# A change to a kernel

A Trainium2 kernel in raw Bass. Each change is traced through the code before it is run; then its result is given, and at the end why.

## The inputs

From the reference program:

~~~python
D_MODEL = 1024
BATCH = 1
SEQ = 512
DEPTH = 1
GRID_W = 64
CTX_LEN = 256
N_HEADS = 16
Q_RANK = 256
KV_RANK = 128
NOPE_DIM = 64
ROPE_DIM = 32
V_DIM = 64
ROPE_THETA = 10000.0
Q_BLOCK = 128
ATTN_SCALE = (NOPE_DIM + ROPE_DIM) ** -0.5
CONV_CH = D_MODEL
CONV_WIDTH = 31
CONV_HALF = CONV_WIDTH // 2
P_HEADS = 8
N_KEYS = 128
N_EXPERTS = N_KEYS * N_KEYS
P_DK = 256
P_TOPK = 16
P_CHUNK = 128
EPS = 1e-6
OFF_Q = 0
OFF_KV = Q_RANK
OFF_CONV = Q_RANK + KV_RANK + ROPE_DIM
OFF_GATE = OFF_CONV + 2 * CONV_CH
N_IN = OFF_GATE + 2 * D_MODEL
DEPTH_2 = 2
N_MIXERS = 2
N_A = (DEPTH_2 + 1) // 2
N_B = DEPTH_2 // 2
A_HEADS = 16
A_QK_DIM = 64
A_V_DIM = 64
A_KV_RANK = 256
IDX_HEADS = 8
IDX_DIM = 64
TOPK_MAX = 256
A_SPLITS = [A_HEADS * A_QK_DIM,
            A_HEADS * A_QK_DIM + A_KV_RANK,
            A_HEADS * A_QK_DIM + A_KV_RANK + IDX_HEADS * IDX_DIM,
            A_HEADS * A_QK_DIM + A_KV_RANK + IDX_HEADS * IDX_DIM + IDX_DIM]
A_IN = A_SPLITS[-1] + IDX_HEADS
def setup_inputs(seed=0):
    out = dict(first_inputs(seed))
    for name, value in second_inputs(seed + 1).items():
        if name != "x":
            out[name + "_2"] = value
    return out
def setup_inputs(seed=0):
    import zlib
    import numpy as np
    out = dict(_drawn_inputs(seed))
    spreads = {}
    factors = {'ctx': 3.555,
     'norm1_g': 5.769,
     'q_norm_g': 8.0,
     'kv_norm_g': 8.0,
     'conv_b': 6.969,
     'conv_ln_g': 5.741,
     'conv_ln_b': 8.0,
     'ada_b_2': 3.517,
     'a_kv_norm_2': 8.0,
     'b_subln_2': 8.0}
    for name, (base, spread) in spreads.items():
        noise = np.random.default_rng([zlib.crc32(name.encode()), seed]).standard_normal(out[name].shape)
        drawn = base * np.exp(spread * noise) if base else spread * noise
        out[name] = __import__('jax').numpy.asarray(drawn.astype(out[name].dtype))
    for name, factor in factors.items():
        out[name] = (out[name] * factor).astype(out[name].dtype)
    return out
~~~

## The kernel

This version passes the check below. Parts that the changes do not touch are left out, as marked.

~~~python
from contextlib import ExitStack
import numpy as np
import concourse.bass as bass
from concourse import mybir
F32 = mybir.dt.float32
F32R = mybir.dt.float32r
U32 = mybir.dt.uint32
ACT = mybir.ActivationFunctionType
ALU = mybir.AluOpType
AX = mybir.AxisListType
P = 128
D = 1024
KC = D // P
T = 512
# ... lines 15 to 18 left out
PAIRS = HEADS // 2
NOPE, ROPE, VD = 64, 32, 64
QK = NOPE + ROPE
CONV_W = 31
HALF_W = CONV_W // 2
# ... lines 24 to 38 left out
SCALE1 = float(QK) ** -0.5
SCALE2 = 64.0 ** -0.5
IW_SCALE = float(IDX_H) ** -0.5 * 64.0 ** -0.5
# ... lines 42 to 45 left out
RING = 4
AHEAD = 3
BLOCKS = 8 * PAIRS
EARLY_CONV = 5 * (CONV_W + 1)
R_IN = 0
R_CONV = 1
R_GATE = R_CONV + 4
R_MLA = R_GATE + 4
R_WO = R_MLA + 2
R_PW = R_WO + 2
R_OUT = R_PW + 2
R_PQ = R_OUT + 2
R_UP = R_PQ + 10
R_G = R_UP + 6
R_F = R_G + GI + 1
R_DSA_IN = R_F + 45
R_DSA = R_DSA_IN + 2
R_AWO = R_DSA + 4
R_MLP1 = R_AWO + 2
R_DIFF = R_MLP1 + 16
R_BWO = R_DIFF + 6
R_MLP2 = R_BWO + 2
ROUNDS = R_MLP2 + 16
CHUNK_ROUNDS = NK // RING
EARLY = 13 + GI
LATE = CHUNK_ROUNDS - EARLY
CHUNKS = RING * CHUNK_ROUNDS
FUSED = RING * LATE
LAG = 2
STEPS = FUSED + CHUNKS
MOD_UP = 16
MODX_N = 32 + 96
MLA_MODS = 24
WO_MODS = MLA_MODS + 8
LATE_MODS = WO_MODS + 16
OUT_MODS = WO_MODS + 24
MLP_MODS = OUT_MODS + 16
MOD_TWOS = (MLP_MODS - OUT_MODS) // 2
_cols = {}
_at = 0
for _name, _n in [("c", 8 * 4), ("b_mod", 48), ("ada_b", 96), ("norm1_g", 8), ("norm2_g", 8),
                  ("q_norm_g", 2), ("kv_norm_g", 1), ("conv_w", 8 * CONV_W), ("conv_b", 8),
                  ("conv_ln_g", 8), ("conv_ln_b", 8), ("final_g", 8), ("ln_g", 32), ("ln_b", 32),
                  ("a_kv_norm", 2), ("b_subln", 1)]:
    _cols[_name] = _at
# ... lines 91 to 96 stand in the diff
    if _n + LAG < FUSED:
        ORDER.append(("up", _n + LAG))
    ORDER.append(("down", _n))
UP_AT = {n: i for i, (kind, n) in enumerate(ORDER) if kind == "up"}
DOWN_AT = {n: i for i, (kind, n) in enumerate(ORDER) if kind == "down"}
DOT_FUSED = 86
DOT_AT = {**{4 + k * (2 * FUSED - 4) // DOT_FUSED: k for k in range(DOT_FUSED)},
          **{2 * FUSED + k * (STEPS - 2 * FUSED - 4) // (NS - DOT_FUSED): DOT_FUSED + k
             for k in range(NS - DOT_FUSED)}}
DOT_STEP = {k: i for i, k in DOT_AT.items()}
UV_RING = 6
def weigh_step(n):
    return 2 if n < 2 else 2 * n if n < FUSED else max(2 * FUSED - 1, n + 2 * FUSED - FUSED - 2)
WEIGH_AT = {}
for _n in range(CHUNKS):
    WEIGH_AT.setdefault(weigh_step(_n), []).append(_n)
def low_step(n):
    if n == 0:
        return 2
    if n < FUSED - 1:
        return 2 * n + 1
    return weigh_step(n) if n <= FUSED else n + FUSED - 1
LOW_AT = {}
for _n in range(CHUNKS):
    LOW_AT.setdefault(low_step(_n), []).append(_n)
def build(nc, w_all, w_mods, w_modr, c_rows, x_t, ctx_t, pack, trig, trig_q, sub_keys, rel_bias, bias_hot, b_lambda, w_uv, out):
    gates_dram = nc.dram_tensor("gates_scratch", [16, P, T], F32).ap()
    peer_gate_dram = nc.dram_tensor("peer_gate_scratch", [P, CHUNK_ROUNDS, GB, P], F32).ap()
    act_dram = nc.dram_tensor("act_scratch", [EARLY, P, RING, ND], F32).ap()
    bias_row_dram = nc.dram_tensor("bias_row_scratch", [HEADS, P, BIAS_Z], F32)
    bias_rows = bias_row_dram.ap()
    crow_dram = nc.dram_tensor("crow_scratch", [1, D], F32)
    with ExitStack() as ctx:
        def sem(name):
            return ctx.enter_context(nc.semaphore(name))
        base = (nc.sbuf_base + 127) // 128 * 128
        def at(kb, name, shape, dt=F32):
            return nc.alloc_sbuf_tensor_at(name, shape, dt, offset=base + int(kb * 1024))
        raw = [at(4 * j, f"raw{j}", [P, 8, P]) for j in range(RING)]
        w_hi = [at(16 + 4 * j, f"w_hi{j}", [P, 8, P], F32R) for j in range(RING)]
        w_lo = [at(32 + 4 * j, f"w_lo{j}", [P, 8, P], F32R) for j in range(RING)]
        mod_in = [at(48 + 4 * j, f"mod_in{j}", [P, D]) for j in range(2)]
        mod_late = [at(125.5 + 4 * x, f"mod_late{x}", [P, D]) for x in range(2)]
# ... lines 140 to 142 left out
        RH = at(72, "RH", [P, KC, T], F32R)
        RL = at(88, "RL", [P, KC, T], F32R)
# ... lines 145 to 163 left out
        S = 125.5
        ypad = at(S, "ypad", [P, KC, T + 2 * HALF_W])
# ... lines 166 to 177 left out
        QT = [[at(kb + 2 * m, f"QT{x}_{m}", [P, T]) for m in range(2)] for x, kb in enumerate((S + 39, 107))]
# ... lines 179 to 209 left out
        crow = at(S + 76, "crow", [P, D])
# ... lines 211 to 237 left out
        KVH = at(S, "KVH", [P, 2, T], F32R)
        KVL = at(S + 4, "KVL", [P, 2, T], F32R)
# ... lines 240 to 270 left out
        ps = ctx.enter_context(nc.psum_tensor("ps", [P, 8, T], F32))
        psf = ps[:].rearrange("p b t -> p (b t)")
        def bank(b, n=T):
            return psf[:, b * T:b * T + n]
# ... lines 275 to 286 left out
        crow_in, crow_done = sem("crow_in"), sem("crow_done")
# ... lines 288 to 296 left out
        gate_free = sem("gate_free")
        gate_out = [sem(f"gate_out{j}") for j in range(2)]
        gen_mm, gen_out = sem("gen_mm"), sem("gen_out")
        s_done, max_done, exp_done, tp_done, tp_evac, pv_done, o_hi, o_lo = (
            sem("s_done"), sem("max_done"), sem("exp_done"), sem("tp_done"),
            sem("tp_evac"), sem("pv_done"), sem("o_hi"), sem("o_lo"))
        tap_done = sem("tap_done")
        rot_done = sem("rot_done")
# ... lines 305 to 381 left out
        def pe_pair(pe, r, b, pairs, ready):
            pe_abreast(pe, r, (b, b + 1), pairs, ready)
# ... lines 384 to 388 left out
        def act_squares(act, tl, src, n, w, ready=None):
# ... lines 390 to 403 left out
        def pe_sums(pe, tl, n, w, b=4):
# ... lines 405 to 421 left out
        def pe_sum(pe, tl, k, n, w, b=4, other=False):
# ... lines 423 to 447 left out
        def act_root(act, tl, n, w, e, b=4, folded=False):
# ... lines 449 to 452 left out
            nc.scalar.activation(root[:, 0:w], bank(b, w), ACT.Sqrt, bias=eps[:, e:e + 1],
                                 scale=1.0 / (n * P)).then_inc(root_done, 1)
            tl["root"] += 1
        def dve_rinv(dve, tl, w, inv=rinv):
# ... lines 457 to 460 left out
        def dve_scale(dve, tl, src, k, w, inv=rinv):
# ... lines 462 to 471 left out
        def dve_scaled(dve, tl, src, n, w, hi=None, lo=None, inv=rinv):
# ... lines 473 to 478 left out
        def act_affine(act, tl, n, w, func, a, b, hi=None, dst=None, k0=0):
            for k in range(k0, k0 + n):
                g = tl["f"]
                act.wait_ge(norm_t, tl["t"] + 1)
                if hi is not None:
                    if tl["lo"] >= 2:
                        act.wait_ge(norm_lo, tl["lo"] - 1)
                    nc.scalar.activation(hi(k), t_sb[g % 2][:, 0:w], func, bias=b(k), scale=a(k))
                    nc.scalar.activation(f_sb[g % 2][:, 0:w], t_sb[g % 2][:, 0:w], func, bias=b(k),
                                         scale=a(k)).then_inc(norm_f, 1)
                    tl["lo"] += 1
                else:
                    nc.scalar.activation(dst(k), t_sb[g % 2][:, 0:w], func, bias=b(k),
                                         scale=a(k)).then_inc(norm_f, 1)
                tl["f"] += 1
                tl["t"] += 1
        def pe_means(pe, tl, src, b):
            for k in range(KC):
                ins = fold4(b, src(k), k == 0, k == KC - 1)
            ins.then_inc(sums_done, 1)
# ... lines 499 to 543 left out
        def pe_about(pe, tl, b):
            pe.wait_ge(centred, tl["cen"] + 1)
            unfold4(b, t_sb[0][:, 0:P]).then_inc(sums_done, 1)
# ... lines 547 to 569 left out
        def pe_dense8(pe, r0, pairs, tl, heads=None):
            made, banks = tl["made"], dense_banks[r0]
            if heads is not None:
                pe_pair(pe, r0, 0, pairs, lambda k: pe.wait_ge(heads, k + 1))
# ... lines 574 to 583 left out
            pe_split(pe, r0 + 1, 2, banks[2], pairs, lambda: pe_about(pe, tl, 6))
# ... lines 585 to 601 left out
        def _(sp):
# ... lines 603 to 628 left out
            sp.dma_start(crow[:], bass.AP(c_rows.tensor, 0, [[0, P], [1, D]])).then_inc(crow_in, 16)
# ... lines 630 to 643 left out
            sp.wait_ge(unit_done, RING * R_WO)
# ... lines 645 to 710 left out
        def _(pool):
# ... lines 712 to 717 left out
            g.memset(ypad[:], 0.0)
# ... lines 719 to 819 left out
        def act_sources(act):
# ... lines 821 to 826 left out
            for p in range(PAIRS):
                hi_ahead(act, *unit_at(0, p, 0))
                act.wait_ge(unit_done, unit_count(0, p, 0))
                sc.activation(Qa[:, p, :], bank(4 + p % 2), ACT.Copy, scale=SCALE2).then_inc(A["q_ev"], 1)
# ... lines 831 to 840 left out
        def act_selected(act):
            sc, A = nc.scalar, att[0]
            def exponential(u, m):
                w, x, c = (u % TB + 1) * P, 2 * u + m, (2 * u + m) % 4
                act.wait_ge(A["mx"], x + 1)
                sc.activation(E2[x % 6][:, 0:w], E2[x % 6][:, 0:w], ACT.Exp, bias=nmax[:, c:c + 1], scale=-1.0,
# ... lines 847 to 862 left out
            act.dma_start(crow4[:], bass.AP(crow_dram, 0, [[0, P], [1, D]])).then_inc(crow_in, 16)
# ... lines 864 to 874 left out
        def act_diff(act):
# ... lines 876 to 879 left out
            def query_out(p):
                act.wait_ge(unit_done, unit_count(1, p, 1))
                sc.activation(q2[p % 2][:], bank(2 if p else 3), ACT.Copy, scale=SCALE2).then_inc(A["q_ev"], 1)
# ... lines 883 to 892 left out
            def exponentials(u):
                w, c = (u % TB + 1) * P, 2 * u % 4
                for m in range(2):
                    e = E2[(2 * u + m) % 6][:, 0:w]
                    act.wait_ge(A["mx"], 2 * u + m + 1)
                    sc.activation(e, e, ACT.Exp, bias=nmax[:, c + m:c + m + 1], scale=-1.0,
# ... lines 899 to 910 left out
            def root_out(p):
                act.wait_ge(A["oss"], p + 1)
                sc.activation(root[:], bank(7), ACT.Sqrt, bias=eps[:, 1:2],
                              scale=1.0 / P).then_inc(A["rt"], 1)
            def head_out(p):
# ... lines 916 to 918 left out
                sc.activation(OH[:, p, :], t_sb[0][:], ACT.Copy, scale=lam[:, 5:6])
                sc.activation(f_sb[0][:], t_sb[0][:], ACT.Copy, scale=lam[:, 5:6]).then_inc(A["ort"], 1)
# ... lines 921 to 963 left out
        def act_mlp(act, tl, a, r0):
            sc, L = nc.scalar, mlp
            for i in range(2):
                for n in range(16):
# ... lines 968 to 972 left out
                    if (a, i, n) == (0, 0, 2):
                        act.dma_start(crow3[:], bass.AP(crow_dram, 0, [[0, P], [1, D]])).then_inc(crow_in, 16)
# ... lines 975 to 983 left out
        def _(act):
# ... lines 985 to 988 left out
            sc.activation(cvec[:, :, 0:4], col("c", 0, 32).rearrange("p (a b) -> p a b", a=8),
                          ACT.Silu).then_inc(cvec_done, 1)
# ... lines 991 to 996 left out
            for q in range(4):
                act.wait_ge(mod_ready, q + 1)
                act_affine(act, tl, 2, T, ACT.Identity, lambda k: gain[:, k, 0:1], lambda k: MOD[:, k, 0:1],
                           hi=rhk, k0=2 * q)
                if q == 1:
                    split_hi(act, 0, 2)
                elif q == 2:
                    hi_ahead(act, R_IN, 0)
            act.wait_ge(ctx_in, 16)
            act_terms(act, tl, lambda k: CX[:, k, :], TC)
            for j in range(2):
                act.wait_ge(unit_done, j + 1)
                sc.activation(cqT[:, j, :], bank(j), ACT.Copy).then_inc(in_evac_a, 1)
                hi_ahead(act, R_IN, 1 + j)
            act_root(act, tl, KC, TC, 0, 5)
            act_affine(act, tl, KC, TC, ACT.Identity, lambda k: gain[:, k, 1:2],
                       lambda k: MOD[:, k, 1:2], hi=lambda k: CH[:, k, :])
            act.wait_ge(in_evac_a, 2)
            act_squares(act, tl, lambda k: cqT[:, k, :], 2, T)
            hi_ahead(act, R_IN, 3)
            for n, (lo, w) in enumerate(((0, T), (T, TC))):
                act.wait_ge(ckv_made, n + 1)
                act_squares(act, tl, lambda k: ckvT[:, lo:lo + w], 1, w)
            def keys_affine(lo, w):
                act_affine(act, tl, 1, w, ACT.Identity, lambda k: col("kv_norm_g"), lambda k: 0.0,
                           hi=lambda k: CKH[:, lo:lo + w])
            def glu_gate(i, j):
                act.wait_ge(unit_done, RING * (R_CONV + i) + j + 1)
                if not isinstance(i, int):
                    act.wait_ge(glu_done, 2 * i)
                sc.activation(sig[j // 2][:], bank(j), ACT.Sigmoid).then_inc(sig_done, 1)
            hi_ahead(act, R_CONV, 0)
            act_root(act, tl, 2, T, 0)
            hi_ahead(act, R_CONV, 1)
            act_affine(act, tl, 2, T, ACT.Identity, lambda k: col("q_norm_g", k),
                       lambda k: 0.0, hi=lambda k: CQH[:, k, :])
            act_root(act, tl, 1, T, 0, 7)
            glu_gate(0, 1)
            hi_ahead(act, R_CONV, 2)
            keys_affine(0, T)
            act_root(act, tl, 1, TC, 0, 5)
            hi_ahead(act, R_CONV, 3)
            glu_gate(0, 3)
            keys_affine(T, TC)
            with act.Fori(1, 4) as i:
                for j in range(RING):
                    hi_ahead(act, R_CONV + i, j)
# ... lines 1044 to 1049 stand in the diff
                    act.wait_ge(unit_done, RING * (R_GATE + i) + j + 1)
                    act.wait_ge(gate_out[j % 2], 32 * i + 16 * (j // 2))
# ... lines 1052 to 1061 stand in the diff
                    ins = sc.activation(KT[x][1][0:NOPE, 0:T], psf[NOPE:P, b * T:b * T + T], ACT.Copy)
                elif k == 1:
                    sc.activation(KT[x][0][0:NOPE, T:KEYS], psf[0:NOPE, b * T:b * T + TC], ACT.Copy)
# ... lines 1065 to 1074 stand in the diff
                elif k == 5:
                    ins = sc.activation(VT[:, T:KEYS], bank(b, TC), ACT.Copy)
                elif k == 6:
                    ins = sc.activation(Vk[x][:, 0:4, :].rearrange("p c k -> p (c k)"), bank(b), ACT.Copy)
                else:
                    ins = sc.activation(Vk[x][:, 4:6, :].rearrange("p c k -> p (c k)"), bank(b, TC), ACT.Copy)
                ins.then_inc(gen_out, 1)
            def exponential(t):
                act.wait_ge(max_done, t + 1)
                if t >= 3:
                    act.wait_ge(tp_done, 2 * (t - 2))
                sc.activation(Pm[t % 3][:], bank(2 * (t % 2), KEYS), ACT.Exp, bias=nmax[:, t % 2:t % 2 + 1],
                              accum_out=psum_row[:, t % 16:t % 16 + 1]).then_inc(exp_done, 1)
            def turned(t, x):
                act.wait_ge(tp_done, 2 * t + x + 1)
                if t % 4 == 0 and t:
                    act.wait_ge(pv_done, t // 2 - 1 + x)
                b = t % 4
                sc.activation(PT[:, 3 * x:3 * x + 3, b * P:(b + 1) * P],
                              bank(4 + x, 3 * P).rearrange("p (c k) -> p c k", c=3), ACT.Copy).then_inc(tp_evac, 1)
            def heads_in(p):
                act.wait_ge(pv_done, 4 * p + 4)
                sc.activation(head_in[:], bank(6), ACT.Copy).then_inc(head_step, 1)
# ... lines 1098 to 1108 stand in the diff
                p, n = t // 8, t % 8
                turned(t, 0)
                turned(t, 1)
                if t + 2 < BLOCKS:
                    exponential(t + 2)
                if n == 0 and p:
                    piece_out(p, 7, 7)
                    heads_in(p - 1)
                if n and p + 1 < PAIRS:
                    piece_out(p + 1, n - 1, 7)
                if n == 3:
                    hi_ahead(act, R_MLA + p // RING, p % RING)
                if n == 5 and p:
                    heads_out(p - 1)
            heads_in(PAIRS - 1)
            heads_out(PAIRS - 1)
            act.dma_start(gate_sb[:], gates_dram[0:8].rearrange("k p t -> p k t")).then_inc(gate_in, 16)
            yk = lambda k: ypad[:, k, 0:T]
            tl["cen"] += 1
            centred_y = act_centred(act, tl)
            def swish(k):
                act_affine(act, tl, 2, T, ACT.Silu, lambda k: col("conv_ln_g", k),
                           lambda k: col("conv_ln_b", k), hi=lambda k: VH[:, k, :], k0=k)
            hi_ahead(act, R_WO, 0)
            act_squares(act, tl, lambda k: yk(k), 4, T, centred_y)
            hi_ahead(act, R_WO, 1)
            act_squares(act, tl, lambda k: yk(k + 4), 4, T, centred_y)
            hi_ahead(act, R_WO, 2)
            act_root(act, tl, KC, T, 0, folded=True)
            hi_ahead(act, R_WO, 3)
            swish(0)
            hi_ahead(act, R_WO + 1, 0)
            swish(2)
            act.wait_ge(wo_evac, 4)
            act.dma_start(gate_sb[:, 0:4], gates_dram[8:12].rearrange("k p t -> p k t")).then_inc(gate_in, 16)
            hi_ahead(act, R_WO + 1, 1)
            swish(4)
            hi_ahead(act, R_WO + 1, 2)
            swish(6)
            act.dma_start(SK[:], sub_keys).then_inc(tables_in, 16)
            act.dma_start(crow1[:], bass.AP(c_rows.tensor, D, [[0, P], [1, D]])).then_inc(crow_in, 16)
            hi_ahead(act, R_WO + 1, 3)
            act.wait_ge(wo_evac, 8)
            act.dma_start(gate_sb[:, 4:8], gates_dram[12:16].rearrange("k p t -> p k t")).then_inc(gate_in2, 16)
            for n in range(8):
                hi_ahead(act, R_PW + n // 4, n % 4)
                if n == 1:
                    act.wait_ge(crow_in, 32)
                    sc.activation(crow1[:], crow1[:], ACT.Silu).then_inc(crow_done, 1)
                    act.wait_ge(crow_done, 2)
                    act.dma_start(crow_dram.ap(), crow1[0:1, :]).then_inc(crow_in, 16)
# ... lines 1160 to 1192 left out
            act.wait_ge(crow_in, 48)
# ... lines 1194 to 1215 left out
            sc.activation(ETn[:, 0:ND], ET[2][:, 0:ND], ACT.Copy, scale=-1.0)
            act.drain().then_inc(e_tp, 1)
            act.dma_start(crow2[:], bass.AP(crow_dram, 0, [[0, P], [1, D]])).then_inc(crow_in, 16)
            for c in range(2, RING):
                act_early(R_UP + 5, 11, c)
            def act_hots(i, s):
                at_col = lambda m, y: m[:, bass.ds(i * 64 + (8 * s + 6 + y), 1)]
                for y in range(2):
                    sc.activation(apart[:, 2 * (s % 2) + y, :], iota[:], ACT.Abs, bias=at_col(ET[0], y), scale=-1.0)
                act.drain()
                for y in range(2):
                    ins = sc.activation(A1[s % 4][:, 6 + y, :], apart[:, 2 * (s % 2) + y, :], ACT.Relu, bias=at_col(ET[2], y),
                                        scale=at_col(ETn, y))
# ... lines 1229 to 1265 left out
            def pair_weight(n):
# ... lines 1267 to 1269 left out
                sc.activation(pair_w[:, n:n + 1], pair_a[:, n % 4:n % 4 + 1], ACT.Copy,
                              scale=pair_g[:, n:n + 1]).then_inc(pair_ready, 1)
# ... lines 1272 to 1295 left out
            for n in range(8):
# ... lines 1297 to 1301 left out
                else:
                    sc.activation(iwT[0:IDX_H, :], psf[0:IDX_H, n * T:(n + 1) * T], ACT.Copy,
                                  scale=IW_SCALE).then_inc(ix_evac, 1)
# ... lines 1305 to 1308 left out
            sc.activation(brow[:], psf[0:HEADS, 6 * T:6 * T + BIAS_Z], ACT.Copy).then_inc(bias_mm, 1)
# ... lines 1310 to 1335 left out
        def dve_mod(dve, slot, times, at_col, row=crow):
# ... lines 1337 to 1546 left out
        def dve_selected(dve):
# ... lines 1548 to 1561 left out
            def mod_late_sum(x):
                if x == 0:
                    dve.wait_ge(crow_in, 80)
# ... lines 1565 to 1574 left out
            for u in range(TB * PAIRS):
# ... lines 1576 to 1584 left out
                if u in late_at:
                    mod_late_sum(late_at.index(u))
# ... lines 1587 to 1661 left out
        def dve_mlp(dve, tl, a, r0):
            v, L = nc.vector, mlp
            g0 = 48 * a + 40
            def row_mod():
                n = tl["mod"]
                if n == MLP_MODS:
                    dve.wait_ge(crow_in, 96)
# ... lines 1669 to 1716 left out
        def _(dve):
# ... lines 1718 to 1770 left out
            v.tensor_tensor(t_sb[0][NOPE:QK], ps[NOPE:QK, 3, :], trig_sb[NOPE:QK], ALU.mult)
            v.tensor_tensor(t_sb[1][NOPE:QK], ps[QK:P, 3, :], trig_sb[QK:P], ALU.mult)
            dve.drain()
            for m in range(2):
                v.tensor_tensor(KT[0][m][NOPE:QK, 0:T], t_sb[0][NOPE:QK], t_sb[1][NOPE:QK], ALU.add)
                v.tensor_copy(KT[0][m][NOPE:QK, T:KEYS], ps[NOPE:QK, 6, 0:TC])
            dve.drain().then_inc(in_evac_d, 1)
            def taps(c, lo, hi):
                for t in range(lo, min(hi, CONV_W)):
                    w = pk[:, bass.ds(c * CONV_W + (_cols["conv_w"] + t), 1)]
                    y = ypad[:, c, t:t + T]
                    acc = f_sb[t % 2]
                    if t == 0:
                        dve.wait_ge(tap_done, 32 * c)
                        ins = v.tensor_scalar(acc[:], y, w, pk[:, bass.ds(c + _cols["conv_b"], 1)],
                                              ALU.mult, ALU.add)
                    elif t == 1:
                        ins = v.tensor_scalar(acc[:], y, w, None, ALU.mult)
                    else:
                        dve.wait_ge(tap_done, 32 * c + t - 1)
                        ins = v.scalar_tensor_tensor(acc[:], y, w, acc[:], ALU.mult, ALU.add)
                    ins.then_inc(tap_done, 1)
            def store_conv(c):
                dve.wait_ge(tap_done, 32 * c + CONV_W)
                v.tensor_tensor(ypad[:, c, 0:T], f_sb[0][:], f_sb[1][:], ALU.add).then_inc(tap_done, 1)
            def conv_steps(lo, hi):
                for g in range(lo, hi):
                    c, t = g // (CONV_W + 1), g % (CONV_W + 1)
                    if t == 0:
                        dve.wait_ge(glu_done, c + 1)
                    if t < CONV_W:
                        taps(c, t, t + 1)
                    else:
                        store_conv(c)
            def glu(i, j):
                dve.wait_ge(sig_done, 2 * i + j // 2 + 1)
                v.tensor_tensor(ypad[:, i * 2 + j // 2, HALF_W:HALF_W + T], bank(j - 1),
                                sig[j // 2][:], ALU.mult).then_inc(glu_done, 1)
            def keys_scaled(lo, w):
                dve_scaled(dve, tl, lambda k: ckvT[:, lo:lo + w], 1, w, lambda k: CKH[:, lo:lo + w],
                           lambda k: CKL[:, lo:lo + w])
            lo_ahead(dve, R_CONV, 0)
            dve_rinv(dve, tl, T)
            lo_ahead(dve, R_CONV, 1)
            dve_scaled(dve, tl, lambda k: cqT[:, k, :], 2, T, lambda k: CQH[:, k, :], lambda k: CQL[:, k, :])
            dve_rinv(dve, tl, T)
            glu(0, 1)
            lo_ahead(dve, R_CONV, 2)
            keys_scaled(0, T)
            dve_rinv(dve, tl, TC)
            lo_ahead(dve, R_CONV, 3)
            glu(0, 3)
            keys_scaled(T, TC)
            dve.drain()
            for u in range(28):
                i, j = u // RING, u % RING
                lo_ahead(dve, R_CONV + 1 + i, j)
# ... lines 1828 to 1836 stand in the diff
                    for x in range(2):
                        v.scalar_tensor_tensor(t_sb[x][0:NOPE], ps[NOPE * x:NOPE * x + NOPE, 6, :], SCALE1,
                                               trig2[NOPE * x:NOPE * x + NOPE], ALU.mult, ALU.mult)
                else:
                    dve.wait_ge(gen_out, 8 * p + 3)
                    for x in range(2):
                        v.tensor_tensor(t_sb[x][0:NOPE], turn_in[NOPE * x:NOPE * x + NOPE],
                                        trig2[NOPE * x:NOPE * x + NOPE], ALU.mult)
                dve.drain()
# ... lines 1846 to 1852 stand in the diff
                                negate=True).then_inc(max_done, 1)
            def inverse_sums(p):
                dve.wait_ge(exp_done, 8 * p + 8)
                c = 8 * (p % 2)
                v.reciprocal(rrow[:, c:c + 8], psum_row[:, c:c + 8]).then_inc(head_step, 1)
            def normalised(p):
                dve.wait_ge(head_step, 4 * p + 3)
                v.tensor_tensor(head_sc[:], bank(6), head_in[:], ALU.mult).then_inc(head_step, 1)
            def low_part(p):
                dve.wait_ge(o_hi, p + 1)
                v.tensor_tensor(RL[:, p, :], head_sc[:], RH[:, p, :].bitcast(F32), ALU.subtract).then_inc(o_lo, 1)
            def mla_conv(p, lo, hi):
# ... lines 1865 to 1873 stand in the diff
            for t in range(BLOCKS):
                p, n = t // 8, t % 8
                if t + 2 < BLOCKS:
                    largest(t + 2)
                if n == 3 and p:
                    normalised(p - 1)
                if n in (0, 3, 6):
                    mod_sum(3 * p + n // 3)
                if n == 4 and p + 1 < PAIRS:
                    rotated(p + 1)
                if n == 5:
                    lo_ahead(dve, R_MLA + p // RING, p % RING)
                if n == 7:
                    if p:
                        low_part(p - 1)
                    inverse_sums(p)
                mla_conv(p, sum(taps_at[:n]), sum(taps_at[:n + 1]))
            normalised(PAIRS - 1)
            low_part(PAIRS - 1)
            dve.drain()
            yk = lambda k: ypad[:, k, 0:T]
            vhk = lambda k: VH[:, k, :]
            vlk = lambda k: VL[:, k, :]
            dve_centre(dve, tl, yk, 5, 7)
            dve.wait_ge(gate_in, 16)
            for n in range(8):
                lo_ahead(dve, R_WO + n // 4, n % 4)
                dve.wait_ge(unit_done, RING * R_WO + n + 1)
                v.tensor_tensor(Mg[:, n, :], bank(n % 4), gate_sb[:, n, :], ALU.mult).then_inc(wo_evac, 1)
                if n == 2:
                    dve_rinv(dve, tl, P)
                if n == 3:
                    tl["mean"] += 1
                    dve.wait_ge(sums_done, tl["mean"])
                    dve_scale(dve, tl, yk, 0, T, bank(5))
                if n < 4:
                    for x in range(2):
                        mod_sum(MLA_MODS + 2 * n + x)
                if 3 <= n < 7:
                    for k in (2 * n - 5, 2 * n - 4):
                        if k < KC:
                            dve_scale(dve, tl, yk, k, T, bank(5))
                        dve_low(dve, tl, vhk, vlk, k - 1, T)
# ... lines 1917 to 1923 left out
            def out_mod(u):
                for x in range(out_mods(u)):
                    m = tl["mod"]
                    if m == WO_MODS:
                        dve.wait_ge(crow_done, 2)
# ... lines 1929 to 2042 left out
            for n in range(8):
                lo_ahead(dve, R_DSA_IN + n // 4, n % 4)
                if n == 0:
                    dve.wait_ge(crow_in, 64)
# ... lines 2047 to 2118 left out
        def pe_sources(pe):
            A, main, kv = att[0], slab(RH, RL), slab(KVH, KVL, 0, 2)
            def flip(p):
# ... lines 2122 to 2124 left out
                elif p >= 2:
# ... lines 2126 to 2130 left out
            for p in range(PAIRS):
                if p >= 2:
                    pe.wait_ge(A["q_ev"], p - 1)
                pe_unit(pe, *unit_at(0, p, 0), 4 + p % 2, main).then_inc(unit_done, 1)
# ... lines 2135 to 2198 left out
        def pe_diff(pe, tl):
            A, mm = att[1], nc.tensor.matmul
            main = slab(RH, RL)
            def part(p, x, b, lo, n):
# ... lines 2203 to 2205 left out
                ins = product(j, range(lo, lo + n), bank(b), main[lo:lo + n], start=(lo == 0), stop=(lo + n == 8))
                if lo + n == 8:
                    ins.then_inc(unit_done, 1)
            def keys(p):
                if p == 2:
                    pe.wait_ge(A["q_ev"], 1)
                elif p > 2:
# ... lines 2213 to 2265 left out
            def out_part(n, lo, hi):
                if lo == 0:
# ... lines 2268 to 2270 left out
                    elif n == 1:
# ... lines 2272 to 2284 left out
            pe_fresh(pe, tl, R_DIFF, (2, 3, 7), main)
# ... lines 2286 to 2288 left out
            for p in range(PAIRS):
# ... lines 2290 to 2293 left out
                elif not more:
# ... lines 2295 to 2329 left out
        def pe_mlp(pe, tl, a, r0):
            L, main = mlp, slab(RH, RL)
            for i in range(2):
                for n in range(16):
                    if 16 * i + n >= RING:
                        pe.wait_ge(L["free"], 32 * a + 16 * i + n + 1 - RING)
                    if i == 0 and n == 0:
                        pe_fresh(pe, tl, r0, (0, 1, 2), main)
                    elif i or n > 2:
                        pe_unit(pe, r0 + i * 8 + n // 4, n % 4, n % 4, main).then_inc(unit_done, 1)
                for n in range(16):
# ... lines 2341 to 2346 left out
                    if (i, n) == (1, 10):
                        middle = lambda: pe_about(pe, tl, 1)
                    elif (i, n) == (1, 15):
# ... lines 2350 to 2370 left out
        def _(pe):
# ... lines 2372 to 2396 left out
            main = slab(RH, RL)
            pe_turning(6, 16)
            def entry_ready(k):
                if k in (1, 3):
                    rows(k // 2 + 2)
                elif k in (2, 4):
                    turned(k // 2 + 1)
                tl["lo"] += 1
                pe.wait_ge(norm_lo, tl["lo"])
            pe_abreast(pe, R_IN, (0, 1), main, entry_ready)
            for j in range(2, RING):
                pe_unit(pe, R_IN, j, j, main)
                if j == 2:
                    pe_total(pe, tl, ckvT, TC, 5)
            for k in range(KC):
                tl["lo"] += 1
                pe.wait_ge(norm_lo, tl["lo"])
                for j in range(2, RING):
                    ins = product(j, (k,), bank(3 + j, TC), [(CH[:, k, :], CL[:, k, :])], start=(k == 0),
                                  stop=(k == KC - 1))
                    if k == KC - 1:
                        ins.then_inc(unit_done, 1)
            pe_sums(pe, tl, 2, T)
            pe_sum(pe, tl, 0, 1, T, 7, True)
            pe.wait_ge(in_evac_a, 2)
            for j in range(RING):
                if j == 2:
                    pe.wait_ge(in_evac_d, 1)
                    pe_sum(pe, tl, 0, 1, TC, 5, True)
                pe_unit(pe, R_CONV, j, j, main).then_inc(unit_done, 1)
            with pe.Fori(1, 4) as i:
                for j in range(RING):
                    pe.wait_ge(glu_done, 2 * i + (j // 2 - 1))
                    pe_unit(pe, R_CONV + i, j, j, main).then_inc(unit_done, 1)
            for j in range(RING):
                pe.wait_ge(glu_done, 7 + j // 2)
                pe_unit(pe, R_GATE, j, j, main).then_inc(unit_done, 1)
            with pe.Fori(1, 4) as i:
                for j in range(RING):
                    pe.wait_ge(gate_free, RING * i + (j + 1 - RING))
                    pe_unit(pe, R_GATE + i, j, j, main).then_inc(unit_done, 1)
            pe.wait_ge(root_done, tl["root"])
            tl["lo"] += 4
            pe.wait_ge(norm_lo, tl["lo"])
            cq = slab(CQH, CQL, 0, 2)
            def piece(p, k, b):
# ... lines 2443 to 2449 stand in the diff
                elif k in (1, 5):
                    ins = product(pp, (4 + k // 4,), bank(b, TC), [(CKH[:, T:KEYS], CKL[:, T:KEYS])])
                elif k == 2:
                    ins = product(pp, (2, 3), bank(b), cq)
                elif k == 3:
# ... lines 2455 to 2461 stand in the diff
                        if c == 0:
                            ins.then_inc(unit_done, 1)
                ins.then_inc(gen_mm, 1)
# ... lines 2465 to 2473 stand in the diff
                o = 2 * (t % 2)
                mm(bank(o), q, KT[p % 2][m][0:QK, 0:T], start=True, stop=True)
                mm(bank(o + 1, TC), q, KT[p % 2][m][0:QK, T:KEYS], start=True, stop=True).then_inc(s_done, 1)
            def turn(t, x):
                pe.wait_ge(exp_done, t + 1)
                if t:
                    pe.wait_ge(tp_evac, 2 * t - 1 + x)
                for c in range(3):
                    ins = nc.tensor.transpose(bank(4 + x)[:, c * P:(c + 1) * P],
                                              Pm[t % 3][:, (3 * x + c) * P:(3 * x + c + 1) * P], ident[:])
                ins.then_inc(tp_done, 1)
            def values(g, x):
                p, half = g // 2, g % 2
                pe.wait_ge(tp_evac, 8 * g + 7 + x)
                if half == 0 and x == 0:
                    pe.wait_ge(gen_out, 8 * p + 8)
                    if p:
                        pe.wait_ge(head_step, 4 * p)
                for c in range(3 * x, 3 * x + 3):
                    for m in range(2):
                        ins = mm(ps[VD * m:VD * m + VD, 6, TC * half:TC * half + TC],
                                 Vk[p % 2][:, c, VD * m:VD * m + VD], PT[:, c, TC * m:TC * m + TC],
                                 start=(c == 0), stop=(c == 5))
                ins.then_inc(pv_done, 1)
            def inverse_rows(p):
                pe.wait_ge(head_step, 4 * p + 2)
                for q in range(4):
                    for m in range(2):
                        c = 8 * (p % 2) + 4 * (q // 2) + 2 * m + q % 2
# ... lines 2503 to 2511 stand in the diff
            for t in range(BLOCKS):
                p, n = t // 8, t % 8
                if t + 2 < BLOCKS:
                    scores(t + 2)
                for x in range(2):
                    if n % 4 == 0 and t:
                        values(t // 4 - 1, x)
                    turn(t, x)
                if n == 0 and p:
                    piece(p, 7, 7)
                if n and p + 1 < PAIRS:
                    piece(p + 1, n - 1, 7)
                if n == 2 and p:
# ... lines 2525 to 2536 stand in the diff
                if n > 1:
                    pe_unit(pe, R_WO + n // 4, n % 4, n % 4, main).then_inc(unit_done, 1)
                if n in (1, 2):
                    for k in range(4 * n - 4, 4 * n):
                        pe_folded(pe, tl, k, 4)
                if n == 3:
                    pe_inverse(pe, tl, 5)
            for n in range(8):
                if n < 4:
                    pe.wait_ge(wo_evac, n + 5 if n else 6)
                else:
                    pe.wait_ge(pw_evac, n - 3)
                if n == 0:
                    pe_fresh(pe, tl, R_PW, (0, 1), slab(VH, VL))
                elif n > 1:
                    pe_unit(pe, R_PW + n // 4, n % 4, n % 4, slab(VH, VL)).then_inc(unit_done, 1)
            pe.wait_ge(lo_done, RING * R_OUT + 1)
            pe.wait_ge(pw_evac, 5)
            for k in range(8):
                pe.wait_ge(m_lo, k + 1)
                ins = product(0, (k,), bank(0), main[k:k + 1], start=(k == 0), stop=(k == 7))
            ins.then_inc(unit_done, 1)
            for n in range(1, 8):
                if n < 4:
                    pe.wait_ge(pw_evac, n + 5)
                else:
                    pe.wait_ge(out_evac, n - 3)
                pe_unit(pe, R_OUT + n // 4, n % 4, n % 4, main).then_inc(unit_done, 1)
                if n >= 2:
                    pe_folded(pe, tl, n - 2, 4)
            for k in (6, 7):
                pe_folded(pe, tl, k, 4)
            def scores_of(g):
                if g == 0:
                    pe.wait_ge(tables_in, 16)
                pe.wait_ge(q_ready, g + 1)
                if g >= 2:
                    pe.wait_ge(sc_evac, g - 1)
                for b in range(TB):
                    ins = mm(bank(6 + g % 2)[:, b * P:(b + 1) * P], qs[g % 2][:, b * P:(b + 1) * P],
                             SK[:, g, :], start=True, stop=True)
                ins.then_inc(sc_done, 1)
            def queries(i, r):
                for j in range(RING):
# ... lines 2581 to 2583 left out
                    if g == 0:
# ... lines 2585 to 2587 left out
                        pe_fresh(pe, tl, r, (4, 5), main)
                    elif g > 1:
                        pe_unit(pe, r, j, 4 + g % 2, main).then_inc(unit_done, 1)
# ... lines 2591 to 2684 left out
            pe_fresh(pe, tl, R_DSA_IN, (0, 1), main)
            for n in range(2, 8):
                if n == 7:
                    pe.wait_ge(relb_made, 1)
                pe_unit(pe, R_DSA_IN + n // 4, n % 4, n, main).then_inc(unit_done, 1)
# ... lines 2690 to 2720 left out
def rope_tables():
# ... lines 2722 to 2727 left out
    for d in range(ROPE):
        ang = (r if d < ROPE // 2 else c).astype(np.float32) * freq[d % n]
        table[NOPE + d] = np.cos(ang)
# ... lines 2731 to 2741 left out
def kernel(**inputs):
# ... lines 2743 to 2753 left out
    stream = [tiles(w_in[:, 0:384]), tiles(np.concatenate([zeros(D, NOPE), kr, kr[:, swap]], 1))]
# ... lines 2755 to 2758 left out
    uq = np.concatenate([uq, uq[..., NOPE:][..., swap]], -1)
    ukv = a["w_ukv"][0].reshape(P, PAIRS, 2, NOPE + VD)
    even, odd = uq[:, :, 0::2].transpose(2, 1, 0, 3), uq[:, :, 1::2].transpose(2, 1, 0, 3)
    pair = [np.concatenate([even[..., 0:NOPE], odd[..., 0:NOPE]], -1),
            np.concatenate([even[..., NOPE:QK], odd[..., NOPE:QK], even[..., QK:P], odd[..., QK:P]], -1),
            ukv[..., 0:NOPE].reshape(P, PAIRS, 1, P).transpose(1, 0, 2, 3),
            ukv[..., NOPE:].reshape(P, PAIRS, 1, P).transpose(1, 0, 2, 3), zeros(PAIRS, P, 2, P)]
# ... lines 2766 to 2808 left out
    parts = [np.stack(cs, -1).transpose(1, 0, 2).reshape(P, 32), cols(a["b_mod"]), cols(a["ada_b_2"]),
             cols(a["norm1_g"]), cols(a["norm2_g"]), cols(a["q_norm_g"]), cols(a["kv_norm_g"]),
             a["conv_w"][0].reshape(CONV_W, 8, P).transpose(2, 1, 0).reshape(P, 8 * CONV_W),
# ... lines 2812 to 2833 left out
~~~

## The check

Each version is built for the chip and then run in the instruction-level simulator with its race detector on. The run must end, and the outputs must be finite and agree with the reference within bounds. A version can fail by a data race, a semaphore race, a deadlock, NaN or inf, wrong values, a read of memory that it has not written, or a refusal by the build. The simulator fills memory that was never written with NaN and refuses most reads of bytes that still belong to an earlier tile. The race detector takes semaphore waits and drains, with what follows from them, as order. Queue order serves between TensorE's matmuls and transposes, except in the row-tile case below; on another engine it does not order a compute instruction's write after an earlier compute instruction's read, whatever the distance. It also counts as data races, when nothing orders them, two engines on one PSUM bank and 32-partition quadrant, reads included; two matmuls from different row tiles of one tiling mode into one bank and quadrant; and two Pool instructions in which different Q7 cores both read or both write the same 16 partitions, the cores being counted from each operand's start partition. A wait on an engine's compute instruction covers its earlier compute instructions. Most reads of SBUF or PSUM bytes last written under another tensor's name are refused, padding included.

## Change 1, to the kernel above

~~~diff
--- before.py
+++ after.py
@@ -91,6 +91,7 @@
     _at += _n
 PACK = _at
 BIAS_Z = 640
+FIRST_PIECES = (4, 5, 2, 0, 1, 3, 6, 7)
 HALF = 4
 ORDER = [("up", n) for n in range(LAG)]
 for _n in range(CHUNKS):
@@ -1044,6 +1045,8 @@
                     if j % 2:
                         glu_gate(i, j)
             act.wait_ge(glu_done, 8)
+            act.wait_ge(crow_in, 16)
+            sc.activation(crow[:], crow[:], ACT.Silu).then_inc(crow_done, 1)
             with act.Fori(0, 4) as i:
                 for j in range(RING):
                     hi_ahead(act, R_GATE + i, j)
@@ -1052,10 +1055,8 @@
                     sc.activation(sig[j % 2][:], bank(j), ACT.Sigmoid).then_inc(gate_free, 1)
                     act.wait_ge(gate_free, RING * i + j + 1)
                     act.dma_start(gates_dram[i * 4 + j], sig[j % 2][:]).then_inc(gate_out[j % 2], 16)
-            act.wait_ge(crow_in, 16)
-            sc.activation(crow[:], crow[:], ACT.Silu).then_inc(crow_done, 1)
             def piece_out(p, k, b):
-                act.wait_ge(gen_mm, 8 * p + k + 1)
+                act.wait_ge(gen_mm, 8 * p + (k if p else FIRST_PIECES.index(k)) + 1)
                 x = p % 2
                 if k == 0:
                     sc.activation(KT[x][0][0:NOPE, 0:T], psf[0:NOPE, b * T:b * T + T], ACT.Copy)
@@ -1065,10 +1066,12 @@
                     ins = sc.activation(KT[x][1][0:NOPE, T:KEYS], psf[NOPE:P, b * T:b * T + TC], ACT.Copy)
                 elif k == 2:
                     if p >= 2:
-                        act.wait_ge(rot_done, p - 1)
+                        act.wait_ge(rot_done, p)
                     ins = sc.activation(turn_in[:], bank(b), ACT.Copy, scale=SCALE1)
                 elif k == 3:
-                    sc.activation(QT[x][0][0:NOPE], psf[0:NOPE, b * T:b * T + T], ACT.Copy, scale=SCALE1)
+                    ins = sc.activation(QT[x][0][0:NOPE], psf[0:NOPE, b * T:b * T + T], ACT.Copy, scale=SCALE1)
+                    if p == 0:
+                        ins.then_inc(gen_out, 1)
                     ins = sc.activation(QT[x][1][0:NOPE], psf[NOPE:P, b * T:b * T + T], ACT.Copy, scale=SCALE1)
                 elif k == 4:
                     ins = sc.activation(VT[:, 0:T], bank(b), ACT.Copy)
@@ -1098,11 +1101,12 @@
             def heads_out(p):
                 act.wait_ge(head_step, 4 * p + 4)
                 sc.activation(RH[:, p, :], head_sc[:], ACT.Copy).then_inc(o_hi, 1)
-            for k in (0, 1, 3, 4, 5, 6, 7):
+            for k in FIRST_PIECES:
                 if k == 6:
                     for x in range(2):
                         act.wait_ge(gate_out[x], 16 * 8)
-                piece_out(0, k, (k + 4) % 8)
+                if k != 2:
+                    piece_out(0, k, (k + 4) % 8)
             exponential(0)
             exponential(1)
             for t in range(BLOCKS):
@@ -1828,9 +1832,6 @@
                 conv_steps(EARLY_CONV * u // 28, EARLY_CONV * (u + 1) // 28)
                 if i < 3 and j % 2:
                     glu(1 + i, j)
-            for x in range(2):
-                dve.wait_ge(gate_out[x], 16 * 8)
-            dve.wait_ge(crow_done, 1)
             def rotated(p):
                 if p == 0:
                     dve.wait_ge(gen_mm, 3)
@@ -1846,7 +1847,7 @@
                 for m in range(2):
                     rows = slice(ROPE * m, ROPE * m + ROPE)
                     ins = v.tensor_tensor(QT[p % 2][m][NOPE:QK], t_sb[0][rows], t_sb[1][rows], ALU.add)
-                ins.then_inc(rot_done if p else gen_out, 1)
+                ins.then_inc(rot_done, 1)
             def largest(t):
                 dve.wait_ge(s_done, t + 1)
                 v.tensor_reduce(nmax[:, t % 2:t % 2 + 1], bank(2 * (t % 2), KEYS), AX.X, ALU.max,
@@ -1865,9 +1866,12 @@
                 conv_steps(EARLY_CONV + 12 * p + lo, EARLY_CONV + 12 * p + hi)
             def mod_sum(n):
                 dve_mod(dve, n % 2, n // 2 + 1, MODX[:, n:n + 1])
+            rotated(0)
+            for x in range(2):
+                dve.wait_ge(gate_out[x], 16 * 8)
+            dve.wait_ge(crow_done, 1)
             for m in range(2):
                 v.tensor_copy(KT[1][m][NOPE:QK], KT[0][m][NOPE:QK])
-            rotated(0)
             largest(0)
             largest(1)
             taps_at = (1, 3, 3, 0, 0, 2, 1, 2)
@@ -2443,7 +2447,7 @@
                 pp = p % RING
                 if p:
                     pe.wait_ge(gen_out, 8 * p + k)
-                if k == 0:
+                if k == (0 if p else FIRST_PIECES[0]):
                     pe.wait_ge(lo_done, RING * R_MLA + p + 1)
                 if k in (0, 4):
                     ins = product(pp, (4 + k // 4,), bank(b), [(CKH[:, 0:T], CKL[:, 0:T])])
@@ -2455,7 +2459,7 @@
                     ins = product(pp, (0, 1), bank(b), cq)
                 else:
                     if k == 6:
-                        pe.wait_ge(gen_out, 8 * p + 6)
+                        pe.wait_ge(gen_out, 8 * p + 6 if p else 2)
                     for c in range(4) if k == 6 else range(4, 6):
                         ins = nc.tensor.transpose(bank(b)[:, c % 4 * P:(c % 4 + 1) * P],
                                                   VT[:, c * P:(c + 1) * P], ident[:])
@@ -2465,9 +2469,10 @@
             def scores(t):
                 p, m, b = t // 8, t // 2 % 2, t // 4 % 2 * 2 + t % 2
                 if t % 8 == 0:
-                    pe.wait_ge(gen_out, 8 * p + 4 if p else 8)
-                    if p:
-                        pe.wait_ge(rot_done, p)
+                    pe.wait_ge(gen_out, 8 * p + 4 if p else 6)
+                    pe.wait_ge(rot_done, p + 1)
+                elif t == 1:
+                    pe.wait_ge(gen_out, 8)
                 if t >= 2:
                     pe.wait_ge(exp_done, t - 1)
                 q = QT[p % 2][m][0:QK, b * P:(b + 1) * P]
@@ -2503,9 +2508,9 @@
                         ins = mm(ps[VD * m:VD * m + VD, 6, q * P:(q + 1) * P],
                                  rrow[:, c:c + 1].to_broadcast([P, VD]), ident[:], start=True, stop=True)
                 ins.then_inc(head_step, 1)
-            for k in range(8):
-                if k == 4:
-                    pe.wait_ge(gate_free, RING * 4)
+            for k in FIRST_PIECES:
+                if k >= 4:
+                    pe.wait_ge(gate_free, RING * 3 + k - 3)
                 piece(0, k, (k + 4) % 8)
             scores(0)
             scores(1)
@@ -2525,12 +2530,17 @@
                     inverse_rows(p - 1)
             values(HEADS - 1, 0)
             values(HEADS - 1, 1)
-            pe.wait_ge(tap_done, KC * (CONV_W + 1))
-            pe_means(pe, tl, lambda k: ypad[:, k, 0:T], 5)
-            inverse_rows(PAIRS - 1)
-            pe_about(pe, tl, 7)
+            def wo_ready(k):
+                if k == 1:
+                    inverse_rows(PAIRS - 1)
+                elif k == 2:
+                    pe.wait_ge(tap_done, KC * (CONV_W + 1))
+                    pe_means(pe, tl, lambda c: ypad[:, c, 0:T], 5)
+                elif k == 5:
+                    pe_about(pe, tl, 7)
+                pe.wait_ge(o_lo, k + 1)
+            pe_pair(pe, R_WO, 0, main, wo_ready)
             tl["cen"] += KC + 1
-            pe_pair(pe, R_WO, 0, main, lambda k: pe.wait_ge(o_lo, k + 1))
             for n in range(1, 8):
                 if n >= 4:
                     pe.wait_ge(wo_evac, n - 3)
~~~

### Trace

1. The hunks, in order.
- `FIRST_PIECES = (4, 5, 2, 0, 1, 3, 6, 7)` is added.
- ACT: the `crow_in` wait and crow Silu move ahead of the gate loop.
- `piece_out`: the gen_mm count for p = 0 follows the new order; the turn_in wait becomes `rot_done` p; piece 3 of p = 0 increments gen_out twice.
- ACT runs the first pieces in the new order, without piece 2.
- DVE: `rotated` always increments rot_done; `rotated(0)` moves ahead of the gate_out and crow_done waits, which now stand before the KT[1] copies.
- PE: `piece` has new lo_done and gen_out waits, `scores` new gen_out and rot_done waits, the first pieces the new order and new gate_free waits.
- PE tail: means (bank 5), inverse rows (bank 6) and about (bank 7) move inside the WO pair (banks 0 and 1).

2. Banks of the first pieces, from `(k + 4) % 8`: 4→0, 5→1, 2→6, 0→4, 1→5, 3→7, 6→2, 7→3. Is each bank free? The last gate round (i = 3) used banks 0..3, with gate_free 13, 14, 15, 16 as ACT finishes each. `RING * 3 + k - 3` gives 13, 14, 15, 16 for k = 4, 5, 6, 7, which match banks 0, 1, 2, 3. Banks 4, 5 and 7 held sums read by `act_root`, and `pe.wait_ge(root_done, tl["root"])` precedes the pieces. Bank 6 was read by DVE before `in_evac_d`, which PE awaited. All eight are free.

3. Weights: piece 4 is now the first reader of unit R_MLA 0, and `k == (0 if p else FIRST_PIECES[0])` puts the lo_done wait on it. The unit is released by `if c == 0: ins.then_inc(unit_done, 1)` on a transpose. Pieces 6 and 7 are still last, so every product comes earlier on PE, where the Trainium skill has matmuls complete in program order.

4. gen_mm is one per piece. ACT waits index + 1: piece 4 at 1, 5 at 2, 0 at 4, 1 at 5, 3 at 6, 6 at 7, 7 at 8. DVE's `dve.wait_ge(gen_mm, 3)` needs piece 2, and the third piece is 2.

5. gen_out for p = 0 was seven ACT increments and one from DVE, so 8. Now: piece 4→1, 5→2, 0→3, 1→4, 3→5 and 6, 6→7, 7→8. The total is still 8, so later counts such as `8 * p + k` hold. Piece 6 on PE reads VT after gen_out 2, which is pieces 4 and 5. `scores(0)` waits 6: KT[0], both QT[0] tiles, and banks 0 and 1 read out. `scores(1)` writes banks 2 and 3 and waits 8, when pieces 6 and 7 have been read out.

6. rot_done is now p + 1 after `rotated(p)`. `scores(8p)` waits p + 1, correct for QT. ACT piece 2 for p ≥ 2 overwrites turn_in, last read by `rotated(p - 1)`, which brings the count to p. For p = 1 nothing has read turn_in, since `rotated(0)` takes bank 6.

7. What did DVE's share of gen_out 8 cover? First, bank 6: `values(0, 0)` overwrites what `rotated(0)` reads, and gen_out 8 no longer includes it. PE's `scores(0)` waited rot_done 1 earlier in its own stream, so this is ordered. Second, t_sb: `rotated(1)` writes tiles read by the adds of `rotated(0)`, and DVE queue order is no help. It waits gen_out 11, from ACT's `piece_out(1, 2)`, after gen_mm 11, from a PE piece issued after that rot_done wait. The chain returns to DVE.

8. `rotated(0)` no longer follows the gate_out waits. Could it write bytes the gate DMAs still read? It writes t_sb and QT[0] rows 64..95. sig and t_sb are used side by side in the GLU phase, so they are separate. The code before the change already wrote QT[0] rows 0..63 from ACT before its gate_out wait at k = 6, and sig is read across partitions, so QT[0] columns are not sig's. gen_mm 3 implies gate_free 14 and all earlier PE work, which covers older ACT readers of t_sb.

9. KT[1] copies still follow the gate_out waits. Their reader is `scores(8)`, after rot_done 2, which comes from a later DVE instruction and covers them. On ACT, the writes before the k = 6 gate_out wait are still VT, KT[0] and QT[0]; Vk comes after it.

10. crow: Silu is in place after `crow_in` 16, and DVE's first `mod_sum` still follows `crow_done` 1. Could the earlier wait block the gates? The SP lines ahead of the crow DMA are left out, except that the issue precedes `sp.wait_ge(unit_done, RING * R_WO)`. No printed line ties it to the gate phase.

11. Tail: `wo_ready(k)` runs before the matmuls of slice k, once per k, as `entry_ready` relies on too. k = 0 needs o_lo 1, long met. Banks 0 and 1 were last scores(62), and `turn(62)` waited exp_done 63, so the ACT and DVE reads are over.

12. Is there a cycle? k = 1: `inverse_rows(7)` waits head_step 30, from `inverse_sums(7)` and `heads_in(7)`; neither needs the pair. It brings 31, so DVE runs `normalised(7)`, ACT `heads_out(7)`, DVE `low_part(7)`, o_lo 8. k = 2: tap_done 256 comes from the DVE loop, which precedes `normalised(7)`. Means go to bank 5 and sums_done rises. DVE then reaches `dve_centre` and increments centred. k = 5: `pe_about` waits for it; DVE needs nothing from the pair by then. Slices 6 and 7 need o_lo 7 and 8, already obtainable. The pair needs no ACT work beyond `heads_out(7)`. No cycle.

13. Banks in the tail: bank 5 was read by `turned(63, 1)`, covered by tp_evac 128 in `values(15, 1)`. Bank 6 was read by `heads_in(7)`, covered by head_step 30. Bank 7 was read by `piece_out(7, 7)`, covered by gen_out 64 in `values`. The open groups stay in banks 0 and 1, and has_written clearing is per bank in the Trainium skill, so the groups in banks 5, 6 and 7 do not disturb them.

14. `tl["cen"] += KC + 1` now follows the pair, so `pe_about` still sees the old value plus 1. Order on sums_done remains means, then about. inverse_rows now precedes the means, so head_step 31 no longer implies that ypad was read; but the writer of ypad, `dve_centre`, waits for the means in bank 5 through sums_done, its helper body being left out.

15. Forecast: a pass. No fault is found on the printed lines. The riskiest new access is PE's overwrite of bank 6 after `rotated(0)`, closed by `pe.wait_ge(rot_done, p + 1)` in `scores`. What remains open is the unseen SP lines before the crow DMA.

Verdict before the run: it passes the check (chance of passing: 86 in 100).

### Result

The version passed the check. It also gave the right result on a Trainium2 chip.

## Why change 1 passed

A near version failed with a data race:

~~~text
PsumBankConflict: PSUM bank conflict (core 0): PE WRITE(ps) and the earlier Activation READ(ps) both use PSUM bank 2, partitions 0-31, and nothing orders them: the earlier instruction is Activation instruction #157 and engine PE is only synchronized with Activation instructions through #156.
Prior Instruction I-2048 : ACT Activation wait:S[gen_mm]>=7 out=[dt.float32@Vk0_117_set:[[768, 128], [1, 512]]] in=[dt.float32@ps_set+1024:[[4096, 128], [1, 512]], 0, 1, 0] func=ActivationFunctionType.Copy  update:S[gen_out]++1
[cut]
~~~

From that version to this one:

~~~diff
--- before.py
+++ after.py
@@ -2472,4 +2472,6 @@
                     pe.wait_ge(gen_out, 8 * p + 4 if p else 6)
                     pe.wait_ge(rot_done, p + 1)
+                elif t == 1:
+                    pe.wait_ge(gen_out, 8)
                 if t >= 2:
                     pe.wait_ge(exp_done, t - 1)
~~~

The easiest place to break is the split of the old wait. For p = 0 `scores(0)` now waits only for `gen_out` 6. That covers pieces 4, 5, 0, 1 and both writes of piece 3, and with them the ACT reads of banks 0 and 1, which `scores(0)` overwrites. Pieces 6 and 7 sit in banks 2 and 3; ACT copies them to `Vk`, raising `gen_out` to 7 and 8.

`scores(1)` has `o = 2`, so it writes exactly banks 2 and 3, and `exp_done` is waited for only from t = 2. Its new lines `elif t == 1:` and `pe.wait_ge(gen_out, 8)` are what order it after those copies. Before the change, the one wait for 8 at t = 0 covered both.

The near version lacks only those lines. Its message has ACT #157, which waits `gen_mm` 7 and raises `gen_out` by one while writing `Vk0`: that is piece 6 reading bank 2. PE is ordered only through #156, the sixth increment. The PE write is not identified in the message; likely it is the first matmul of `scores(1)`.

The deciding rule, that two engines on one bank and quadrant must be ordered even when one only reads, comes from the message and from the Trainium skill's PSUM page, which calls the collision a hardware error. The near version on a chip: not run.

The trace in hindsight. The forecast was right. Step 5 decided it: it recounted the eight increments, gave `scores(0)` banks 0 and 1 at 6, and `scores(1)` banks 2 and 3 at 8, which is the gap the near version left open. Step 15 named bank 6 as the riskiest access; that one is closed too, by the `rot_done` wait. Step 8 inferred the placement of `sig` from how the code uses it, its allocation being left out, step 10 left the SP lines before the crow DMA open, and step 14 leaned on the left-out body of `dve_centre`. The pass settles these for the simulator's race detector and for deadlock; the chip run adds only that its result was right.

To carry over. When a semaphore wait is lowered so that the first of several PSUM writers can start earlier, recount which reads the old value covered and check that each later writer, here `scores(1)` on banks 2 and 3, has a wait for the rest, its own or one earlier in its engine's stream.
